# A change to a kernel

A Trainium2 kernel in Tile for eight cores. Each change is traced through the code before it is run; then its result is given, and at the end why.

## The inputs

From the reference program:

~~~python
D_MODEL = 2048
BATCH = 1
SEQ = 512
DEPTH = 1
M_HEADS = 4
M_DQK = 128
M_DV = 256
M_CHUNK = 128
GATE_CAP = 15.0
A_HEADS = 8
A_DH = 64
A_DV = 2 * A_DH
Q_BLOCK = 128
ROPE_THETA = 10000.0
D_FF = -(-8 * D_MODEL // (3 * 256)) * 256
N_BRANCH = 2
EPS = 1e-6
M_WIDTH = M_HEADS * M_DV
A_WIDTH = A_HEADS * A_DV
SPLIT_SIZES = (M_HEADS * M_DQK, M_HEADS * M_DQK, M_WIDTH, M_WIDTH, 4 * M_HEADS,
               A_HEADS * 2 * A_DH, A_HEADS * 2 * A_DH, A_WIDTH, N_BRANCH * D_MODEL)
D_IN = sum(SPLIT_SIZES)
IN_OFFSETS = tuple(int(o) for o in np.cumsum(SPLIT_SIZES)[:-1])
kernel_name = 'hybrid_mlstm_diffattn_encoder'
_first_inputs = setup_float32
_narrow_inputs = setup_float32
~~~

The reference program's inputs, by name, type and shape, before any split over the cores:

~~~text
x: bfloat16 [1, 512, 2048]
norm1_w: bfloat16 [1, 2048]
w_in: bfloat16 [1, 2048, 10256]
b_igate: bfloat16 [1, 2, 4]
b_fgate: bfloat16 [1, 2, 4]
b_branch_gate: bfloat16 [1, 4096]
mlstm_norm_w: bfloat16 [1, 1024]
lam_q1: bfloat16 [1, 64]
lam_k1: bfloat16 [1, 64]
lam_q2: bfloat16 [1, 64]
lam_k2: bfloat16 [1, 64]
attn_norm_w: bfloat16 [1, 128]
w_branch_m: bfloat16 [1, 1024, 2048]
w_branch_a: bfloat16 [1, 1024, 2048]
w_out: bfloat16 [1, 2048, 2048]
norm2_w: bfloat16 [1, 2048]
w_ffn_in: bfloat16 [1, 2048, 11264]
w_ffn_out: bfloat16 [1, 5632, 2048]
final_norm_w: bfloat16 [2048]
~~~

## The kernel

This version passes the check below. Parts that the changes do not touch are left out, as marked.

~~~python
import math
import ml_dtypes
import numpy as np
import concourse.bass as bass
import concourse.tile as tile
from concourse import mybir
BF = mybir.dt.bfloat16
F32 = mybir.dt.float32
A = mybir.AluOpType
AF = mybir.ActivationFunctionType
AX = mybir.AxisListType
ALL = ("core_a", "core_b", "hbm")
GROUPS = [list(range(8))]
EPS = 1e-6
T = 512
D = 2048
FF = 704
LAM_INIT = 0.8 - 0.6 * math.exp(0.0)
def input_shard_spec() -> dict[str, tuple]:
    return {
        "w_branch_m": (None, None, ALL),
        "w_branch_a": (None, None, ALL),
        "w_out": (None, None, ALL),
        "w_ffn_out": (None, None, ALL),
        "mlstm_norm_w": (None, ALL),
        "norm2_w": (None, ALL),
        "final_norm_w": (ALL,),
    }
def _consts():
    p = np.arange(128)
    ident = np.eye(128)
    perm = np.zeros((128, 128))
    perm[p ^ 32, p] = 1.0
    up = 1.0 * (p[:, None] <= p[None, :])
    lo = 1.0 * (p[:, None] >= p[None, :])
    cb = np.concatenate([perm, up, lo, 2.0 * ident, (1 - up) * 30000.0, (1 - lo) * 30000.0], 1)
    t = np.arange(T)
    inv = 10000.0 ** (-np.arange(0, 64, 2) / 64.0)
    ang = t[None, :] * inv[p % 32][:, None]
    sgn = np.where(p % 64 < 32, 1.0, -1.0)[:, None]
    cs = np.concatenate([np.cos(ang), np.sin(ang) * sgn], 1)
    return tuple(a.astype(ml_dtypes.bfloat16) for a in (ident, cb, cs))
def kernel(tc: tile.TileContext, ins: dict, outs: list) -> None:
    nc = tc.nc
    PE, DVE, ACT, POOL, SP = nc.tensor, nc.vector, nc.scalar, nc.gpsimd, nc.sync
    out = outs[0]
    x = ins["x"][0]
    w_in = ins["w_in"][0]
    id_np, cb_np, cs_np = _consts()
    id_d = nc.inline_tensor(id_np, name="c_id")
    cb_d = nc.inline_tensor(cb_np, name="c_bf")
    cs_d = nc.inline_tensor(cs_np, name="c_cs")
    from contextlib import ExitStack
    with ExitStack() as es:
        sb = es.enter_context(tc.sbuf_pool(name="sb", bufs=1))
        wk = es.enter_context(tc.sbuf_pool(name="wk", bufs=2))
        pa = es.enter_context(tc.psum_pool(name="pa", bufs=3))
        pb = es.enter_context(tc.psum_pool(name="pb", bufs=2))
        pc_ = es.enter_context(tc.psum_pool(name="pc", bufs=2))
        pd_ = es.enter_context(tc.psum_pool(name="pd", bufs=1))
        def acc(shape=(128, 512), dt=F32):
            return pa.tile(list(shape), dt, name="acc", tag="acc")
        def aux(shape=(128, 512), dt=F32):
            return pb.tile(list(shape), dt, name="aux", tag="aux")
        def sc(shape=(128, 512), dt=F32):
            return pc_.tile(list(shape), dt, name="sc", tag="sc")
        xv = x.rearrange("(c p) d -> p c d", p=128)
        xm = sb.tile([128, 4, 256], BF, name="xm")
        ACT.dma_start(out=xm[:], in_=xv[:, :, bass.ds(ACT.partition_id() * 256, 256)])
        ACT.preload_act_table_set("natural_log_exp_and_others")
        sync_dep = mybir.DependencyInfo(mybir.DependencyClass.Sync, mybir.DependencyReason.DATA)
        queue = []
        def load(out, in_, depth=3):
            i = SP.dma_start(out=out, in_=in_)
            if len(queue) >= depth:
                tc.add_manual_dep(i.ins, queue[-depth], sync_dep, reason="bound the loads in flight")
            queue.append(i.ins.name)
            return i
        ident = sb.tile([128, 128], BF, name="ident")
        SP.dma_start(out=ident[:], in_=id_d[:, :])
        xt = sb.tile([128, 4, D], BF, name="xt", tag="t1")
        def load_x(g):
            load(xt[:, :, g * 512 : (g + 1) * 512], xv[:, :, g * 512 : (g + 1) * 512])
        load_x(0)
        vr = sb.tile([16, 128], BF, name="vr")
        vr2 = sb.tile([16, 128], BF, name="vr2")
        DVE.memset(vr2[:], 0.0)
        SP.dma_start(out=vr[:], in_=ins["norm1_w"][0].rearrange("(k p) -> k p", p=128))
        load_x(1)
        pid = nc.sync.partition_id()
        hid = pid // 2
        wA = sb.tile([128, 6, 16, 128], BF, name="wA", tag="t4")
        wv = w_in.rearrange("(k p) c -> p k c", p=128)
        def load_w(i, off, depth=3):
            for h in range(2):
                load(wA[:, i, h * 8 : h * 8 + 8, :], wv[:, h * 8 : h * 8 + 8, bass.ds(off, 128)], depth)
        load_x(2)
        wg = sb.tile([128, 16, 16], BF, name="wg")
        SP.dma_start(out=wg[:], in_=wv[:, :, 3072:3088])
        load_x(3)
        gb = sb.tile([128, 2, 2, 4], BF, name="gb")
        SP.dma_start(out=gb[:, :, 0, :], in_=ins["b_igate"][0:1].rearrange("o d h -> o (d h)").to_broadcast([128, 8]))
        SP.dma_start(out=gb[:, :, 1, :], in_=ins["b_fgate"][0:1].rearrange("o d h -> o (d h)").to_broadcast([128, 8]))
        load_w(0, pid % 2 * 512 + hid * 128)
        cb = sb.tile([128, 768], BF, name="cb")
        SP.dma_start(out=cb[:], in_=cb_d[:, :])
        perm, ident2 = cb[:, 0:128], cb[:, 384:512]
        tri, mask = (cb[:, o : o + 256].rearrange("p (d t) -> p d t", d=2) for o in (128, 512))
        load_w(1, 3088 + pid * 128, depth=2)
        cs = sb.tile([128, 1024], BF, name="cs", tag="t10")
        SP.dma_start(out=cs[:], in_=cs_d[:, :])
        load_w(2, 4112 + pid * 128, depth=2)
        load_w(4, 1024 + pid * 128, depth=2)
        load_w(3, 5136 + pid * 128, depth=2)
        load_w(5, 2048 + pid * 128, depth=2)
        lamv = sb.tile([128, 4, 64], BF, name="lamv")
        for i, n in enumerate(("lam_q1", "lam_k1", "lam_q2", "lam_k2")):
            SP.dma_start(out=lamv[:, i, :], in_=ins[n][0:1, :].to_broadcast([128, 64]))
        mnw = sb.tile([128, 128], BF, name="mnw")
        SP.dma_start(out=mnw[:], in_=ins["mlstm_norm_w"][0:1, :].to_broadcast([128, 128]))
        SP.dma_start(out=vr2[0:2, :], in_=ins["norm2_w"][0].rearrange("(k p) -> k p", p=128))
        SP.dma_start(out=vr2[2:3, :], in_=ins["attn_norm_w"][0:1, :])
        for g in range(2):
            SP.dma_start(
                out=vr2[3 + 2 * g : 5 + 2 * g, :],
                in_=ins["b_branch_gate"][0][bass.ds(g * 2048 + pid * 256, 256)].rearrange("(k p) -> k p", p=128),
            )
        wgt = sb.tile([128, 2, 16, 256], BF, name="wgt", tag="t3")
        for g in range(2):
            for h in range(2):
                ks = slice(h * 8, h * 8 + 8)
                load(wgt[:, g, ks, :], wv[:, ks, bass.ds(6160 + g * 2048 + pid * 256, 256)])
        big = sb.tile([128, 12288], BF, name="big", tag="t13")
        mall = big[:, 0:4096].rearrange("p (r t) -> p r t", r=8)
        wb = big[:, 4096:8192].rearrange("p (g k c) -> p g k c", g=2, k=8)
        wo = big[:, 8192:12288].rearrange("p (k c) -> p k c", k=16)
        for g, n in ((1, "w_branch_a"), (0, "w_branch_m")):
            load(wb[:, g], ins[n][0].rearrange("(k p) c -> p k c", p=128))
        for h in range(2):
            ks = slice(h * 8, h * 8 + 8)
            load(wo[:, ks, :], ins["w_out"][0].rearrange("(k p) c -> p k c", p=128)[:, ks, :])
        fwb = sb.tile([128, 256], BF, name="fwb")
        SP.dma_start(out=fwb[:], in_=ins["final_norm_w"].rearrange("(o f) -> o f", o=1).to_broadcast([128, 256]))
        wfi = sb.tile([128, 16, 2 * FF], BF, name="wfi", tag="t12")
        fv = ins["w_ffn_in"][0].rearrange("(k p) c -> p k c", p=128)
        for kk in range(4):
            for g in range(2):
                load(
                    wfi[:, kk * 4 : kk * 4 + 4, g * FF : (g + 1) * FF],
                    fv[:, kk * 4 : kk * 4 + 4, bass.ds(g * 5632 + pid * FF, FF)],
                    2,
                )
        eng = mybir.EngineType
        region = es.enter_context(tc.manual_schedule(engines={eng.PE, eng.DVE, eng.Activation, eng.Pool}))
        onesq = sb.tile([128, 128], BF, name="onesq")
        DVE.memset(onesq[:], 1.0)
        warm = sb.tile([128, 512], BF, name="warm", tag="mq")
        DVE.memset(warm[:], 0.0)
        hv = DVE.partition_id() // 2
        onesf = sb.tile([128, 128], F32, name="onesf")
        DVE.memset(onesf[:], 1.0)
        onesb = onesq[:, 0:1]
        epsc = sb.tile([128, 4], F32, name="epsc")
        DVE.memset(epsc[:], EPS)
        nhalf = sb.tile([128, 4], F32, name="nhalf")
        DVE.memset(nhalf[:], -0.5)
        z4 = sb.tile([128, 4], F32, name="z4")
        DVE.memset(z4[:], 0.0)
        zero = sb.tile([1, T], F32, name="zero", tag="t8")
        DVE.memset(zero[:], 0.0)
        identf = sb.tile([128, 128], F32, name="identf")
        DVE.tensor_copy(identf[:], ident[:])
        def rsqrt_pool(t):
            n = t.shape[-1]
            POOL.tensor_tensor(out=t, in0=t, in1=epsc[:, :n], op=A.add)
            POOL.tensor_tensor(out=t, in0=t, in1=nhalf[:, :n], op=A.pow)
        vc = sb.tile([128, 48], F32, name="vc")
        def vec_cols(a, src):
            pv = aux((128, 16), BF)
            PE.transpose(pv[:], src[:], ident[0:16, 0:16])
            DVE.tensor_copy(vc[:, a : a + 16], pv[:])
        xT = sb.tile([128, 16, T], BF, name="xT", tag="t2")
        wp = pd_.tile([128, 512], F32, name="o", tag="o")
        for i in range(8):
            PE.matmul(wp[:], onesq[:], warm[:], start=i == 0, stop=i == 7)
        vec_cols(0, vr)
        sqm = sb.tile([128, 4], F32, name="sqm")
        for c in range(4):
            jk = wk.tile([128, 256], BF, name="jk", tag=f"gd{c % 2}")
            if c % 2:
                ACT.activation(jk[:], xm[:, c, :], AF.Square, accum_out=sqm[:, c : c + 1])
            else:
                DVE.tensor_tensor_reduce(
                    out=jk[:], in0=xm[:, c, :], in1=xm[:, c, :], scale=1.0, scalar=0.0, op0=A.mult, op1=A.add, accum_out=sqm[:, c : c + 1]
                )
        sqall = sb.tile([128, 8, 4], F32, name="sqall")
        with tc.collective(replica_groups=GROUPS, shared_outs=[sqall[:]], sems=1, stream="ex") as cc:
            inc = cc.remote_dma_broadcast_einops(sqall[:], sqm[:], remote_sem=cc.sems[0], repeat="R p f -> S p R f")
            cc.wait_inc(cc.sems[0], inc, acquire=[sqall[:]])
        pG = acc((128, 4, 16))
        def transposed(ks):
            for k in ks:
                pt = (aux, sc)[k % 2]((128, 4, 128), BF)
                for c in range(4):
                    PE.transpose(pt[:, c, :], xt[:, c, k * 128 : (k + 1) * 128], ident[:])
                pt_ = pt[:].rearrange("p c t -> p (c t)")
                if k % 4 in (0, 2):
                    ACT.activation(xT[:, k, :], pt_, AF.Copy, scale=vc[:, k : k + 1])
                else:
                    DVE.tensor_scalar(out=xT[:, k, :], in0=pt_, scalar1=vc[:, k : k + 1], scalar2=None, op0=A.mult)
        def gate_mm(ks):
            for k in ks:
                for c in range(4):
                    PE.matmul(
                        pG[:, c, :], xT[:, k, c * 128 : (c + 1) * 128], wg[:, k, :], start=k == 0 and c == 0, stop=k == 15 and c == 3
                    )
        transposed(range(0, 4))
        transposed(range(4, 8))
        transposed(range(8, 12))
        gate_mm(range(0, 12))
        r1 = sb.tile([128, 4], F32, name="r1")
        DVE.reduce_sum(r1[:], sqall[:].rearrange("p r c -> p c r"), axis=AX.X)
        ACT.activation(r1[:], r1[:], AF.Ln, scale=1.0 / D, bias=epsc[:, 0:1])
        ACT.activation(r1[:], r1[:], AF.Exp, scale=-0.5)
        transposed(range(12, 16))
        r1h = sb.tile([128, 4], F32, name="r1h")
        DVE.tensor_scalar(out=r1h[:], in0=r1[:], scalar1=0.5, scalar2=None, op0=A.mult)
        gate_mm(range(12, 16))
        def row_bcast(dst, cols):
            n = cols.shape[-1]
            pr = aux((128, n * 128))
            for c in range(n):
                dg = wk.tile([128, 128], F32, name="dg")
                DVE.tensor_scalar(out=dg[:], in0=identf[:], scalar1=cols[:, c : c + 1], scalar2=None, op0=A.mult)
                PE.matmul(pr[:, c * 128 : (c + 1) * 128], onesf[:], dg[:], start=True, stop=True)
            ACT.copy(dst, pr[:])
        def proj_rows(i, evac):
            ps = acc()
            for k in range(16):
                PE.matmul(ps[:], wA[:, i, k, :], xT[:, k, :], start=k == 0, stop=k == 15)
                if k < 15:
                    yield
            yield evac(ps)
        def steps(g, n):
            for _ in range(n):
                r = next(g)
            return r
        G = sb.tile([128, 4, 16], F32, name="G")
        DVE.tensor_tensor(out=G[:], in0=pG[:], in1=r1[:].unsqueeze(2).to_broadcast([128, 4, 16]), op=A.mult)
# ... lines 250 to 255 left out
        g4 = sb.tile([128, 4, 4], F32, name="g4")
        DVE.tensor_copy(
            g4[:].unsqueeze(3), G[:].rearrange("p c (dg h) -> p c dg h", h=4)[:, :, :, bass.ds(hv, 1)]
        )
        DVE.tensor_scalar(out=g4[:], in0=g4[:], scalar1=600.0, scalar2=None, op0=A.min)
        ge = sb.tile([128, 4, 4], F32, name="ge")
        ACT.activation(ge[:], g4[:], AF.Exp, scale=2.0 / 15.0)
        mqk = sb.tile([128, T], BF, name="mqk", tag="mqk")
        r1b = sb.tile([128, T], F32, name="r1b")
        def evac_mqk(ps):
            DVE.tensor_tensor(out=mqk[:], in0=ps[:], in1=r1b[:], op=A.mult)
# ... lines 267 to 270 left out
        DVE.tensor_scalar(out=ge[:], in0=ge[:], scalar1=1.0, scalar2=None, op0=A.add)
        DVE.reciprocal(ge[:], ge[:])
        DVE.tensor_scalar(out=ge[:], in0=ge[:], scalar1=-30.0, scalar2=15.0, op0=A.mult, op1=A.add)
        ge4 = ge[:].rearrange("p c (d g) -> p c d g", g=2)
        nlf = sb.tile([128, 2, 4], F32, name="nlf")
        ACT.activation(nlf[:].rearrange("p d c -> p c d"), ge4[:, :, :, 1], AF.Exp, scale=-1.0)
        ACT.activation(nlf[:], nlf[:], AF.Ln, bias=1.0)
        def split(src, shape, name):
            hl = sb.tile([128, 2, *shape], BF, name=name)
            DVE.tensor_copy(hl[:, 0], src)
            DVE.tensor_tensor(out=hl[:, 1], in0=src, in1=hl[:, 0], op=A.subtract)
            return hl
        ne = sb.tile([128, 2, 2, 4], F32, name="ne")
# ... lines 284 to 286 left out
        DVE.tensor_tensor(out=ne[:, 1], in0=ne[:, 1], in1=nlf[:], op=A.subtract)
        nh = split(ne[:], (2, 2, 4), "nh")
        steps(gq, 7)
        pcu = aux((128, 2, 4))
        for d in range(2):
            for part in range(2):
                PE.matmul(pcu[:, d, :], tri[:, d, :], nh[:, part, 0, d, :], start=d == 0 and part == 0, stop=False)
                PE.matmul(pcu[:, d, :], onesq[:], nh[:, part, 1, d, :], start=False, stop=d == 1 and part == 1)
        cum = sb.tile([128, 2, 4], F32, name="cum")
        DVE.tensor_copy(cum[:], pcu[:])
        av = sb.tile([128, 2, 4], F32, name="av")
        DVE.tensor_tensor(out=av[:], in0=cum[:], in1=ge4[:, :, :, 0].rearrange("p c d -> p d c"), op=A.add)
        ah = split(av[:], (2, 4), "ah")
        steps(gq, 2)
        with tc.collective(replica_groups=GROUPS, shared_outs=[mall], sems=1, stream="eq") as cc:
            inc = cc.remote_dma_broadcast_einops(mall, mqk[:], remote_sem=cc.sems[0], repeat="R p f -> S p R f")
            cc.wait_inc(cc.sems[0], inc, acquire=[mall])
        csr = sb.tile([128, 2, T], BF, name="csr", tag="t6")
        def evac_raw(ps):
            raw = wk.tile([128, T], BF, name="raw", tag="e0")
            ACT.copy(raw[:], ps[:])
            return raw
        ga = proj_rows(1, evac_raw)
        steps(ga, 2)
        mrow = sb.tile([1, 2, T], BF, name="mrow")
        prs = []
        for d in range(2):
            pr = aux((1, T))
            for c in range(4):
                for part in range(2):
                    PE.matmul(
                        pr[:, c * 128 : (c + 1) * 128],
                        ah[:, part, d, c : c + 1],
                        ident[:],
                        start=c == 0 and part == 0,
                        stop=c == 3 and part == 1,
# ... lines 323 to 329 left out
        WP = sb.tile([128, 4, 4, T], BF, name="WP", tag="t1")
        Wd = []
        for d in range(2):
            pm = sc()
            PE.matmul(pm[:], onesq[0:1, :], mrow[:, d, :], start=True, stop=True)
            md = aux((128, 4, 128))
            PE.matmul(md[:], onesq[0:1, :], mrow[:, d, :], start=True, stop=False)
            PE.matmul(md[:], ident[:], mask[:, d, :].unsqueeze(1).to_broadcast([128, 4, 128]), start=False, stop=True)
            W = WP[:, d]
            for i in range(4):
                ACT.activation(W[:, i, i * 128 : (i + 1) * 128], md[:, i, :], AF.Exp, scale=-1.0, bias=av[:, d, i : i + 1])
                lo_, hi_ = ((i + 1) * 128, T) if d == 0 else (0, i * 128)
                if hi_ > lo_:
                    ACT.activation(W[:, i, lo_:hi_], pm[:, lo_:hi_], AF.Exp, scale=-1.0, bias=av[:, d, i : i + 1])
            Wd.append(W)
            if d == 0:
                steps(ga, 2)
        raw = steps(ga, 8)
        mq = sb.tile([128, T], BF, name="mq")
        mk_ = sb.tile([128, T], BF, name="mk")
        P = [WP[:, 2 + d] for d in range(2)]
        def pair_qk():
            DVE.tensor_copy(mq[:].unsqueeze(1), mall[:, bass.ds(hv * 2, 1), :])
            DVE.tensor_scalar(
                out=mk_[:].unsqueeze(1), in0=mall[:, bass.ds(hv * 2 + 1, 1), :], scalar1=128.0**-0.5, scalar2=None, op0=A.mult
            )
        def mlstm_s(i):
            s = aux()
            PE.matmul(s[:], mk_[:, i * 128 : (i + 1) * 128], mq[:], start=True, stop=True)
            DVE.tensor_tensor(out=P[0][:, i, i * 128 :], in0=s[:, i * 128 :], in1=Wd[0][:, i, i * 128 :], op=A.mult)
            DVE.tensor_tensor(out=P[1][:, i, : (i + 1) * 128], in0=s[:, : (i + 1) * 128], in1=Wd[1][:, i, : (i + 1) * 128], op=A.mult)
        def rotate(raw):
            t1 = wk.tile([128, T], BF, name="rt", tag="e1")
            DVE.tensor_tensor(out=t1[:], in0=raw[:], in1=csr[:, 0, :], op=A.mult)
            t2 = wk.tile([128, T], BF, name="ru", tag="p1")
            DVE.tensor_tensor(out=t2[:], in0=raw[:], in1=csr[:, 1, :], op=A.mult)
            return t1, t2
        psum = {}
        def rotated(i, t):
            pr = psum["ro"] = sc()
            PE.matmul(pr[:], ident[:], t[0][:], start=True, stop=False)
            PE.matmul(pr[:], perm, t[1][:], start=False, stop=True)
        def rot_out(i):
            ro = sb.tile([128, T], BF, name=f"ro{i}", tag=("junk", "junk2")[i - 1])
            ACT.copy(ro[:], psum["ro"][:])
            return ro
        tq = rotate(raw)
        gk = proj_rows(2, evac_raw)
        steps(gk, 4)
        pf = aux((128, 2, 4))
        for d in range(2):
            for c in range(4):
                PE.matmul(pf[:, d, c : c + 1], mrow[:, d, c * 128 : (c + 1) * 128], onesq[0:1, 0:1], start=d == 0 and c == 0, stop=d == 1 and c == 3)
        fl = sb.tile([128, 2, 4], F32, name="fl")
        DVE.tensor_tensor(out=fl[:], in0=cum[:], in1=pf[:], op=A.subtract)
# ... lines 385 to 397 left out
        lj = sb.tile([128, 2, 64], F32, name="lj")
        ls = sb.tile([128, 2], F32, name="ls")
        le = sb.tile([128, 2], F32, name="le")
        nlam = sb.tile([128, 1], F32, name="nlam")
        n2h, bh = vc[:, 32:34], vc[:, 36:40]
        anws = sb.tile([128, 1], F32, name="anws")
        def lam():
            for i in range(2):
                DVE.tensor_tensor(out=lj[:, i, :], in0=lamv[:, 2 * i, :], in1=lamv[:, 2 * i + 1, :], op=A.mult)
            DVE.reduce_sum(ls[:], lj[:], axis=AX.X)
            ACT.activation(le[:], ls[:], AF.Exp)
            DVE.scalar_tensor_tensor(out=nlam[:], in0=le[:, 1:2], scalar=-LAM_INIT, in1=le[:, 0:1], op0=A.add, op1=A.subtract)
        def vcd():
            DVE.tensor_copy(vc[:, 16:32], psum["vc"][:])
            DVE.tensor_scalar(out=anws[:], in0=vc[:, 18:19], scalar1=1.0 - LAM_INIT, scalar2=None, op0=A.mult)
            DVE.tensor_scalar(out=n2h, in0=vc[:, 16:18], scalar1=0.5, scalar2=None, op0=A.mult)
            DVE.tensor_scalar(out=bh, in0=vc[:, 19:23], scalar1=0.5, scalar2=None, op0=A.mult)
        haT = sb.tile([128, T], BF, name="haT")
        hmT = sb.tile([128, T], BF, name="hmT")
        probs, ro_k = {}, []
        def score(c, m):
            s = psum["s", c, m] = sc()
            kT = ro_k[0]
            PE.matmul(s[:], qT[64 * m : 64 * m + 64, c * 128 : c * 128 + 128], kT[64 * m : 64 * m + 64, :], start=True, stop=True)
        def row_max(c, m):
            mx = wk.tile([128, 1], F32, name=f"mx{m}")
            nm = wk.tile([128, 1], F32, name=f"nm{m}")
            DVE.reduce_max(mx[:], psum["s", c, m][:], axis=AX.X)
            DVE.tensor_scalar(out=nm[:], in0=mx[:], scalar1=-0.125, scalar2=None, op0=A.mult)
            probs["nm", c, m] = nm
        def soft(c, m):
            if m == 0:
                probs["den", c] = wk.tile([128, 2], F32, name="den")
            e = probs["e", c, m] = wk.tile([128, T], BF, name=f"e{m}")
            den = probs["den", c]
            ACT.activation(
                e[:], psum["s", c, m][:], AF.Exp, scale=0.125, bias=probs["nm", c, m][:], accum_out=den[:, m : m + 1]
            )
        def att_dg(c):
            rr = wk.tile([128, 2], F32, name="rr")
            DVE.reciprocal(rr[:], probs["den", c][:])
            DVE.tensor_tensor(out=rr[:, 1:2], in0=rr[:, 1:2], in1=nlam[:], op=A.mult)
            dgs = probs["dg", c] = wk.tile([128, 2, 128], BF, name="dgs")
            for m in range(2):
                DVE.tensor_scalar(out=dgs[:, m, :], in0=ident[:], scalar1=rr[:, m : m + 1], scalar2=None, op0=A.mult)
        def att_pt(c):
            pt = psum["pt", c] = aux((128, 4, 128))
            for m in range(2):
                for k in range(4):
                    PE.matmul(
                        pt[:, k, :],
                        probs["e", c, m][:, k * 128 : (k + 1) * 128],
                        probs["dg", c][:, m, :],
                        start=k == 0 and m == 0,
                        stop=k == 3 and m == 1,
                    )
        def att_pc(c):
            pT = probs["pT", c] = wk.tile([128, 4, 128], BF, name="pT")
            ACT.copy(pT[:], psum["pt", c][:])
        def att_o(c):
            if c % 2 == 0:
                psum["o", c // 2] = pd_.tile([128, 2, 128], F32, name="o", tag="o")
            for k in range(4):
                PE.matmul(
                    psum["o", c // 2][:, c % 2, :],
                    probs["pT", c][:, k, :],
                    va[:, k, :],
                    start=k == 0 and c % 2 == 0,
                    stop=k == 3 and c % 2 == 1,
                )
        def norm_stats(hf):
            o = psum["o", hf]
            sso = probs["sso", hf] = wk.tile([128, 2], F32, name="sso")
            for i in range(2):
                oj = wk.tile([128, 128], F32, name="oj")
                ACT.activation(oj[:], o[:, i, :], AF.Square, scale=128.0**-0.5, accum_out=sso[:, i : i + 1])
            ob = probs["ob", hf] = wk.tile([128, 2, 128], BF, name="ob")
            ACT.copy(ob[:], o[:])
        def norm_diag(hf):
            probs["on", hf] = [wk.tile([128, 128], BF, name=f"on{i}") for i in range(2)]
            for i in range(2):
                DVE.tensor_scalar(
                    out=probs["on", hf][i][:], in0=ident[:], scalar1=probs["sso", hf][:, i : i + 1], scalar2=None, op0=A.mult
                )
        def norm_mm(hf):
            ot = psum["ot", hf] = aux((128, 2, 128))
            for i in range(2):
                PE.matmul(ot[:, i, :], probs["ob", hf][:, i, :], probs["on", hf][i][:], start=i == 0, stop=i == 1)
        def norm_out(hf):
            dst = haT[:, hf * 256 : hf * 256 + 256].rearrange("p (i t) -> p i t", i=2)
            DVE.tensor_scalar(out=dst, in0=psum["ot", hf][:], scalar1=anws[:], scalar2=None, op0=A.mult)
        def gather_h(i, hf, src):
            dst, sem = halls[:, i, hf], hx.sems[2 * i + hf]
            inc = hx.remote_dma_broadcast_einops(dst, src[:, hf * 256 : hf * 256 + 256], remote_sem=sem, repeat="R p f -> S p R f")
            hx.wait_inc(sem, inc, acquire=[dst])
        rsm = sb.tile([128, 4], F32, name="rsm")
        def hm_sum():
            DVE.tensor_tensor(
                out=rsm[:].unsqueeze(1),
                in0=ssall[:, bass.ds(hv * 2, 1), :],
                in1=ssall[:, bass.ds(hv * 2 + 1, 1), :],
                op=A.add,
            )
        def hm_gate():
            DVE.tensor_scalar(out=mnh[:], in0=mnw[:], scalar1=0.5, scalar2=None, op0=A.mult)
            for j in range(4):
                DVE.scalar_tensor_tensor(out=sg[:, j, :], in0=sg[:, j, :], scalar=1.0, in1=mnh[:], op0=A.add, op1=A.mult)
            for j in range(4):
                DVE.scalar_tensor_tensor(
                    out=hg[:, j, :], in0=hs[:, j, :], scalar=rsm[:, j : j + 1], in1=sg[:, j, :], op0=A.mult, op1=A.mult
                )
        def hm_mm():
            ht = psum["ht"] = aux((128, 4, 128), BF)
            for j in range(4):
                PE.transpose(ht[:, j, :], hg[:, j, :], ident[:])
        def hm_out():
            ACT.copy(hmT[:], psum["ht"][:].rearrange("p j t -> p (j t)"))
        mnh = sb.tile([128, 128], BF, name="mnh")
        vm = sb.tile([128, 4, 128], BF, name="vm")
        sg = sb.tile([128, 4, 128], F32, name="sg", tag="t7")
        va = sb.tile([128, 4, 128], BF, name="va")
        def independent():
            for i in (4, 3, 5):
                ps = psum["proj", i] = acc((128, 4, 128))
                for k in range(16):
                    for c in range(4):
                        PE.matmul(
                            ps[:, c, :], xT[:, k, c * 128 : (c + 1) * 128], wA[:, i, k, :], start=k == 0 and c == 0, stop=k == 15 and c == 3
                        )
                    yield
            for g_ in range(8):
                t0, j, g = g_ // 4 * 256, g_ // 2 % 2, 1 - g_ % 2
                ps = psum["gate", g_] = acc((128, 256))
                for k in range(16):
                    PE.matmul(ps[:], wgt[:, g, k, j * 128 : (j + 1) * 128], xT[:, k, t0 : t0 + 256], start=k == 0, stop=k == 15)
                    if k % 2:
                        yield
        def tok_out(dst, i):
            DVE.tensor_tensor(out=dst[:], in0=psum["proj", i][:], in1=r1[:].unsqueeze(2).to_broadcast([128, 4, 128]), op=A.mult)
        def o_tanh():
            for c in range(4):
                ACT.activation(sg[:, c, :], psum["proj", 5][:, c, :], AF.Tanh, scale=r1h[:, c : c + 1])
        def gate_norm(g_):
            ps, t0 = psum["gate", g_], g_ // 4 * 256
            DVE.tensor_tensor(out=ps[:], in0=ps[:], in1=r1b[:, t0 : t0 + 256], op=A.mult)
        def gate_tanh(g_):
            t0, j, g = g_ // 4 * 256, g_ // 2 % 2, 1 - g_ % 2
            ACT.activation(
                th[:, g, j, t0 : t0 + 256], psum["gate", g_][:], AF.Tanh, scale=0.5, bias=bh[:, 2 * g + j : 2 * g + j + 1]
            )
        pieces = independent()
        def fill(n):
            for _ in range(n):
                next(pieces)
        hs = sb.tile([128, 4, 128], F32, name="hs", tag="t9")
        hg = sb.tile([128, 4, 128], BF, name="hg")
        ssm = sb.tile([128, 4], F32, name="ssm")
        ssall = sb.tile([128, 8, 4], F32, name="ssall")
        rd = sb.tile([128, 2, 4], F32, name="rd")
        def mlstm_num():
            num = psum["num"] = [acc((128, 4, 128)) for _ in range(2)]
            dn = psum["dn"] = aux((128, 2, 4))
            for j in range(4):
                for d in range(2):
                    blocks = range(j + 1) if d == 0 else range(j, 4)
                    for i in blocks:
                        w = P[d][:, i, j * 128 : (j + 1) * 128]
                        last = j == 3 and i == 3
                        PE.matmul(num[d][:, j, :], w, vm[:, i, :], start=j == 0 and i == 0, stop=last)
                        PE.matmul(dn[:, d, j : j + 1], w, onesb, start=j == 0 and d == 0 and i == 0, stop=last and d == 1)
        def mlstm_den():
            DVE.tensor_copy(rd[:], psum["dn"][:])
            DVE.scalar_tensor_tensor(out=rd[:], in0=rd[:], scalar=-1.0, in1=rd[:], op0=A.mult, op1=A.max)
            DVE.tensor_tensor(out=rd[:], in0=rd[:], in1=fl[:], op=A.max)
            DVE.reciprocal(rd[:], rd[:])
        def mlstm_fwd():
            for j in range(4):
                ACT.activation(hs[:, j, :], psum["num"][0][:, j, :], AF.Copy, scale=rd[:, 0, j : j + 1])
        def mlstm_bwd():
            for j in range(4):
                DVE.scalar_tensor_tensor(
                    out=hs[:, j, :], in0=psum["num"][1][:, j, :], scalar=rd[:, 1, j : j + 1], in1=hs[:, j, :], op0=A.mult, op1=A.add
                )
        def mlstm_ss():
            for j in range(4):
                hj = wk.tile([128, 128], F32, name="hj")
                ACT.activation(hj[:], hs[:, j, :], AF.Square, scale=1.0 / 16.0, accum_out=ssm[:, j : j + 1])
            inc = hx.remote_dma_broadcast_einops(ssall[:], ssm[:], remote_sem=hx.sems[4], repeat="R p f -> S p R f")
            hx.wait_inc(hx.sems[4], inc, acquire=[ssall[:]])
        def vc_mm():
            psum["vc"] = aux((128, 16), BF)
            PE.transpose(psum["vc"][:], vr2[:], ident[0:16, 0:16])
        th = sb.tile([128, 2, 2, T], BF, name="th", tag="th")
        hx = h_exchange = halls = None
        def open_exchange():
            nonlocal hx, h_exchange, halls
            halls = sb.tile([128, 2, 2, 8, 256], BF, name="halls", tag="t1")
            h_exchange = tc.collective(replica_groups=GROUPS, shared_outs=[halls[:], ssall[:]], sems=5, stream="eh")
            hx = h_exchange.__enter__()
        def send_m():
            for hf in range(2):
                gather_h(0, hf, hmT)
        ops = {
            "lam": lam, "vc": vc_mm, "vcd": vcd, "rotk": lambda: rotated(2, tk), "rok": lambda: ro_k.append(rot_out(2)),
            "vm": lambda: tok_out(vm, 4), "va": lambda: tok_out(va, 3), "sg": o_tanh, "open": open_exchange,
            "num": mlstm_num, "den": mlstm_den, "hf": mlstm_fwd, "hb": mlstm_bwd, "ss": mlstm_ss,
            "rsa": hm_sum, "rsp": lambda: rsqrt_pool(rsm[:]), "hmd": hm_gate, "ht": hm_mm, "hmt": hm_out, "gm": send_m,
        }
        one = {
            "dg": att_dg, "pt": att_pt, "pc": att_pc, "o": att_o, "ns": norm_stats, "on": norm_diag, "ot": norm_mm,
            "np": lambda h: rsqrt_pool(probs["sso", h][:]), "ha": norm_out, "ga": lambda h: gather_h(1, h, haT),
            "ge": gate_norm, "gt": gate_tanh, "f": fill,
        }
        two = {"s": score, "rm": row_max, "ex": soft}
        order = """
            f6 lam rotk vc f1 rok vcd f2 s00 s01 rm00 f3 rm01 f1 ex00 f3 ex01 s10 vm s11 dg0 num open rm10 rm11 ex10
            pt0 den ex11 s20 f1 pc0 rm20 s21 f1 hf f1 dg1 f2 ex20 f1 rm21 pt1 s30 hb pc1 f2 ex21 f2 rm30 ss f1 s31 f1
            dg2 f2 ex30 rm31 pt2 f1 pc2 f2 ex31 va f3 dg3 o0 o1 f1 ns0 pt3 rsa f1 pc3 np0 o2 f1 o3 f1 rsp ns1 f1 on0
# ... lines 616 to 618 left out
        for step in order.split():
# ... lines 620 to 623 left out
            elif name in two:
                two[name](int(arg[0]), int(arg[1]))
            else:
                one[name](int(arg))
        h_exchange.__exit__(None, None, None)
        def gates(g_):
            fill(8)
            gate_norm(g_)
            gate_tanh(g_)
        yall = sb.tile([128, 2, 8, 2, 256], BF, name="yall", tag="t4")
        x2r = sb.tile([128, 2, T], BF, name="x2r", tag="t10")
        ssx = sb.tile([128, 2, 8, 2], F32, name="ssx")
        x2h = {0: big[:, 0:4096].rearrange("p (r j t) -> p r j t", r=8, j=2)}
        def branches(hf):
            t0 = hf * 256
            ysend = sb.tile([128, 2, 256], BF, name=f"ys{hf}", tag=f"ys{hf}")
            for j in range(2):
                gated = []
                for g in (1, 0):
# ... lines 643 to 645 left out
                    gd = wk.tile([128, 256], BF, name=f"gd{g}", tag=f"e{g}")
                    DVE.scalar_tensor_tensor(out=gd[:], in0=th[:, g, j, t0 : t0 + 256], scalar=1.0, in1=ps[:], op0=A.add, op1=A.mult)
                    gated.append(gd)
                DVE.tensor_tensor(out=ysend[:, j, :], in0=gated[0][:], in1=gated[1][:], op=A.add)
            with tc.collective(replica_groups=GROUPS, shared_outs=[yall[:, hf]], sems=1, stream=f"e2{hf}") as cc:
                inc = cc.remote_dma_broadcast_einops(yall[:, hf], ysend[:], remote_sem=cc.sems[0], repeat="R p j f -> S p R j f")
                cc.wait_inc(cc.sems[0], inc, acquire=[yall[:, hf]])
        def w_out(hf):
            t0 = hf * 256
            xs = sb.tile([128, 2, 256], BF, name=f"xs{hf}", tag=f"ys{hf}")
            s2 = sb.tile([128, 2, 256], BF, name=f"s2{hf}", tag="mqk")
            for j in range(2):
                ps = acc((128, 256))
                for c in range(2):
                    PE.matmul(ps[:, c * 128 : (c + 1) * 128], xm[:, hf * 2 + c, j * 128 : (j + 1) * 128], ident2, start=c == 0, stop=False)
                for k in range(16):
                    PE.matmul(ps[:], wo[:, k, j * 128 : (j + 1) * 128], yall[:, hf, k // 2, k % 2, :], start=False, stop=k == 15)
                DVE.tensor_scalar(out=xs[:, j, :], in0=ps[:], scalar1=n2h[:, j : j + 1], scalar2=None, op0=A.mult)
                ACT.activation(s2[:, j, :], ps[:], AF.Square, scale=0.5 * D**-0.5)
                DVE.tensor_scalar(out=x2r[:, j, t0 : t0 + 256], in0=ps[:], scalar1=0.5, scalar2=None, op0=A.mult)
            with tc.collective(replica_groups=GROUPS, shared_outs=[x2h[hf]], sems=1, stream=f"e3{hf}") as cc:
                inc = cc.remote_dma_broadcast_einops(x2h[hf], xs[:], remote_sem=cc.sems[0], repeat="R p j f -> S p R j f")
                cc.wait_inc(cc.sems[0], inc, acquire=[x2h[hf]])
            return s2
        def sum_squares(hf, s2):
            pq = aux((128, 2))
            ssend = sb.tile([128, 2], F32, name=f"ssend{hf}")
            for j in range(2):
                for c in range(2):
                    PE.matmul(pq[:, c : c + 1], s2[:, j, c * 128 : (c + 1) * 128], onesb, start=j == 0 and c == 0, stop=j == 1 and c == 1)
            DVE.tensor_copy(ssend[:], pq[:])
            with tc.collective(replica_groups=GROUPS, shared_outs=[ssx[:, hf]], sems=1, stream=f"es{hf}") as cc:
                inc = cc.remote_dma_broadcast_einops(ssx[:, hf], ssend[:], remote_sem=cc.sems[0], repeat="R p f -> S p R f")
                cc.wait_inc(cc.sems[0], inc, acquire=[ssx[:, hf]])
        hid_t = sb.tile([128, 2, 6, 256], BF, name="hidT", tag="t8")
        rs2b = sb.tile([128, T], F32, name="rs2b", tag="t7")
        def norm2(hf):
            r2 = sb.tile([128, 2], F32, name=f"r2{hf}")
            DVE.reduce_sum(r2[:], ssx[:, hf].rearrange("p r c -> p c r"), axis=AX.X)
            rsqrt_pool(r2[:])
            row_bcast(rs2b[:, hf * 256 : hf * 256 + 256], r2[:])
        def ffn_mm(hf, j):
            def rhs(k):
                return x2h[hf][:, k // 2, k % 2, :]
# ... lines 690 to 700 left out
        def ffn_act(hf, j, p):
# ... lines 702 to 705 left out
            g_ = wk.tile([128, 256], F32, name="fg", tag="e0")
            u_ = wk.tile([128, 256], BF, name="fu", tag="p1")
            tg = wk.tile([128, 256], BF, name="ft", tag="e1")
# ... lines 709 to 713 left out
        def send_hidden(hf, ha, q):
            if q < 3:
                j0, j1 = ((0, 2), (2, 4), (4, 5))[q]
                dst = ha[:, j0 * 2048 : j1 * 2048].rearrange("p (r j f) -> p r j f", r=8, f=256)
                with tc.collective(replica_groups=GROUPS, shared_outs=[dst], sems=1, stream=f"e4{hf}{q}") as cc:
                    inc = cc.remote_dma_broadcast_einops(
                        dst, hid_t[:, hf, j0:j1, :], remote_sem=cc.sems[0], repeat="R p j f -> S p R j f"
                    )
                    cc.wait_inc(cc.sems[0], inc, acquire=[dst])
                return
            tail = ha[:, 10240:11264].rearrange("p (i f) -> p i f", f=256)
            with tc.collective(replica_groups=GROUPS, shared_outs=[tail], sems=1, stream=f"e4{hf}3") as cc:
# ... lines 726 to 730 left out
                )
                cc.wait_inc(cc.sems[0], inc, acquire=[tail])
        branches(0)
        gates(4)
# ... lines 735 to 740 left out
        x2h[1] = sb.tile([128, 8, 2, 256], BF, name="x2b", tag="t2")[:]
# ... lines 742 to 745 left out
        after = ffn_act(0, 1, p1)
        s21 = w_out(1)
        wfo = sb.tile([128, 44, 256], BF, name="wfo", tag="t3")
        fo = ins["w_ffn_out"][0]
        for r in range(8):
            i = load(wfo[:, r * 5 : r * 5 + 5, :], fo[r * FF : r * FF + 640, :].rearrange("(j p) c -> p j c", p=128))
            if r == 0:
                tc.add_manual_dep(i.ins, after.ins.name, sync_dep, reason="leave the links to the exchanges")
# ... lines 754 to 761 left out
        hA = sb.tile([128, 44 * 256], BF, name="hA", tag="t4")
# ... lines 763 to 768 left out
        hB = sb.tile([128, 44 * 256], BF, name="hB", tag="t13")
# ... lines 770 to 775 left out
        def koff(j, r):
            q, base, n = ((0, 0, 2), (0, 0, 2), (2, 4096, 2), (2, 4096, 2), (4, 8192, 1))[j]
            return base + (r * n + j - q) * 256
        ks = [(koff(j, r), r * 5 + j) for q in ((0, 1), (2, 3), (4,)) for r in range(8) for j in q]
        ks += [(10240 + i * 256, 40 + i) for i in range(4)]
        tail = sb.tile([128, 4, 8 * 130 + D // 2], F32, name="tail", tag="t12")
        for c in range(4):
# ... lines 783 to 789 left out
            snd = wk.tile([128, 130], F32, name="snd", tag="pT")
            ssf = snd[:, 128:129]
            fj = wk.tile([128, 256], BF, name="fj", tag="p")
# ... lines 793 to 795 left out
            with tc.collective(replica_groups=GROUPS, shared_outs=[gat], sems=1, stream=f"e5{c}") as cc:
                inc = cc.remote_dma_broadcast_einops(gat[:, :, 0:129], snd[:, 0:129], remote_sem=cc.sems[0], repeat="R p f -> S p R f")
                cc.wait_inc(cc.sems[0], inc, acquire=[gat])
            fr = wk.tile([128, 1], F32, name="fr")
            DVE.reduce_sum(fr[:], gat[:, :, 128:129].rearrange("p r o -> p (r o)"), axis=AX.X)
# ... lines 801 to 810 left out
~~~

## The check

Each version is built for the chip and then run in the instruction-level simulator with its race detector on. The run must end, and the outputs must be finite and agree with the reference within bounds. A version can fail by a data race, a semaphore race, a deadlock, NaN or inf, wrong values, a read of memory that it has not written, or a refusal by the build. The simulator fills memory that was never written with NaN and refuses most reads of bytes that still belong to an earlier tile. Tile gives a tile its slot at its first write; tiles of one tag take their slots in the order in which the code first writes them, while other ready work may be reordered; a deadlock over slots is found when the kernel is built. The race detector takes semaphore waits and drains, with what follows from them, as order. Queue order serves between TensorE's matmuls and transposes, except in the row-tile case below; on another engine it does not order a compute instruction's write after an earlier compute instruction's read, whatever the distance. It also counts as data races, when nothing orders them, two engines on one PSUM bank and 32-partition quadrant, reads included; two matmuls from different row tiles of one tiling mode into one bank and quadrant; and two Pool instructions in which different Q7 cores both read or both write the same 16 partitions, the cores being counted from each operand's start partition. A wait on an engine's compute instruction covers its earlier compute instructions. Most reads of SBUF or PSUM bytes last written under another tensor's name are refused, padding included.

## Change 1, to the kernel above

~~~diff
--- before.py
+++ after.py
@@ -18,6 +18,8 @@
 LAM_INIT = 0.8 - 0.6 * math.exp(0.0)
 def input_shard_spec() -> dict[str, tuple]:
     return {
+        "x": (None, None, ALL),
+        "norm1_w": (None, ALL),
         "w_branch_m": (None, None, ALL),
         "w_branch_a": (None, None, ALL),
         "w_out": (None, None, ALL),
@@ -64,9 +66,13 @@
             return pb.tile(list(shape), dt, name="aux", tag="aux")
         def sc(shape=(128, 512), dt=F32):
             return pc_.tile(list(shape), dt, name="sc", tag="sc")
-        xv = x.rearrange("(c p) d -> p c d", p=128)
         xm = sb.tile([128, 4, 256], BF, name="xm")
-        ACT.dma_start(out=xm[:], in_=xv[:, :, bass.ds(ACT.partition_id() * 256, 256)])
+        SP.dma_start(out=xm[:], in_=x.rearrange("(c p) d -> p c d", p=128))
+        ident = sb.tile([128, 128], BF, name="ident")
+        ACT.dma_start(out=ident[:], in_=id_d[:, :])
+        vr = sb.tile([2, 128], BF, name="vr")
+        vr2 = sb.tile([16, 128], BF, name="vr2")
+        ACT.dma_start(out=vr[:], in_=ins["norm1_w"][0].rearrange("(k p) -> k p", p=128))
         ACT.preload_act_table_set("natural_log_exp_and_others")
         sync_dep = mybir.DependencyInfo(mybir.DependencyClass.Sync, mybir.DependencyReason.DATA)
         queue = []
@@ -76,32 +82,20 @@
                 tc.add_manual_dep(i.ins, queue[-depth], sync_dep, reason="bound the loads in flight")
             queue.append(i.ins.name)
             return i
-        ident = sb.tile([128, 128], BF, name="ident")
-        SP.dma_start(out=ident[:], in_=id_d[:, :])
-        xt = sb.tile([128, 4, D], BF, name="xt", tag="t1")
-        def load_x(g):
-            load(xt[:, :, g * 512 : (g + 1) * 512], xv[:, :, g * 512 : (g + 1) * 512])
-        load_x(0)
-        vr = sb.tile([16, 128], BF, name="vr")
-        vr2 = sb.tile([16, 128], BF, name="vr2")
-        DVE.memset(vr2[:], 0.0)
-        SP.dma_start(out=vr[:], in_=ins["norm1_w"][0].rearrange("(k p) -> k p", p=128))
-        load_x(1)
+        wv = w_in.rearrange("(r j p) c -> j p r c", j=2, p=128)
+        wg = sb.tile([128, 16, 16], BF, name="wg")
+        for h in range(2):
+            SP.dma_start(out=wg[:, h * 8 : h * 8 + 8, :], in_=wv[h, :, :, 3072:3088])
         pid = nc.sync.partition_id()
         hid = pid // 2
         wA = sb.tile([128, 6, 16, 128], BF, name="wA", tag="t4")
-        wv = w_in.rearrange("(k p) c -> p k c", p=128)
         def load_w(i, off, depth=3):
             for h in range(2):
-                load(wA[:, i, h * 8 : h * 8 + 8, :], wv[:, h * 8 : h * 8 + 8, bass.ds(off, 128)], depth)
-        load_x(2)
-        wg = sb.tile([128, 16, 16], BF, name="wg")
-        SP.dma_start(out=wg[:], in_=wv[:, :, 3072:3088])
-        load_x(3)
+                load(wA[:, i, h * 8 : h * 8 + 8, :], wv[h, :, :, bass.ds(off, 128)], depth)
+        load_w(0, pid % 2 * 512 + hid * 128, depth=1)
         gb = sb.tile([128, 2, 2, 4], BF, name="gb")
         SP.dma_start(out=gb[:, :, 0, :], in_=ins["b_igate"][0:1].rearrange("o d h -> o (d h)").to_broadcast([128, 8]))
         SP.dma_start(out=gb[:, :, 1, :], in_=ins["b_fgate"][0:1].rearrange("o d h -> o (d h)").to_broadcast([128, 8]))
-        load_w(0, pid % 2 * 512 + hid * 128)
         cb = sb.tile([128, 768], BF, name="cb")
         SP.dma_start(out=cb[:], in_=cb_d[:, :])
         perm, ident2 = cb[:, 0:128], cb[:, 384:512]
@@ -129,7 +123,7 @@
         for g in range(2):
             for h in range(2):
                 ks = slice(h * 8, h * 8 + 8)
-                load(wgt[:, g, ks, :], wv[:, ks, bass.ds(6160 + g * 2048 + pid * 256, 256)])
+                load(wgt[:, g, ks, :], wv[h, :, :, bass.ds(6160 + g * 2048 + pid * 256, 256)])
         big = sb.tile([128, 12288], BF, name="big", tag="t13")
         mall = big[:, 0:4096].rearrange("p (r t) -> p r t", r=8)
         wb = big[:, 4096:8192].rearrange("p (g k c) -> p g k c", g=2, k=8)
@@ -154,6 +148,7 @@
         region = es.enter_context(tc.manual_schedule(engines={eng.PE, eng.DVE, eng.Activation, eng.Pool}))
         onesq = sb.tile([128, 128], BF, name="onesq")
         DVE.memset(onesq[:], 1.0)
+        DVE.memset(vr2[:], 0.0)
         warm = sb.tile([128, 512], BF, name="warm", tag="mq")
         DVE.memset(warm[:], 0.0)
         hv = DVE.partition_id() // 2
@@ -175,15 +170,32 @@
             POOL.tensor_tensor(out=t, in0=t, in1=epsc[:, :n], op=A.add)
             POOL.tensor_tensor(out=t, in0=t, in1=nhalf[:, :n], op=A.pow)
         vc = sb.tile([128, 48], F32, name="vc")
-        def vec_cols(a, src):
-            pv = aux((128, 16), BF)
-            PE.transpose(pv[:], src[:], ident[0:16, 0:16])
-            DVE.tensor_copy(vc[:, a : a + 16], pv[:])
         xT = sb.tile([128, 16, T], BF, name="xT", tag="t2")
+        sqall = sb.tile([128, 8, 4], F32, name="sqall")
+        ex = tc.collective(replica_groups=GROUPS, shared_outs=[xT[:], sqall[:]], sems=3, stream="ex")
+        cc = ex.__enter__()
+        def gather(i, dst, src):
+            inc = cc.remote_dma_broadcast_einops(dst, src, remote_sem=cc.sems[i], repeat="R p f -> S p R f")
+            cc.wait_inc(cc.sems[i], inc, acquire=[dst])
         wp = pd_.tile([128, 512], F32, name="o", tag="o")
-        for i in range(8):
-            PE.matmul(wp[:], onesq[:], warm[:], start=i == 0, stop=i == 7)
-        vec_cols(0, vr)
+        def warm_up(n):
+            for i in range(n):
+                PE.matmul(wp[:], onesq[:], warm[:], start=i == 0, stop=i == n - 1)
+        warm_up(4)
+        pv = aux((128, 2), BF)
+        PE.transpose(pv[:], vr[:], ident[0:2, 0:2])
+        DVE.tensor_copy(vc[:, 0:2], pv[:])
+        xs_ = sb.tile([128, 2, T], BF, name="xs_", tag="t1")
+        for j in range(2):
+            pt = sc((128, 4, 128), BF)
+            for c in range(4):
+                PE.transpose(pt[:, c, :], xm[:, c, j * 128 : (j + 1) * 128], ident[:])
+            pt_ = pt[:].rearrange("p c t -> p (c t)")
+            if j:
+                ACT.activation(xs_[:, j, :], pt_, AF.Copy, scale=vc[:, j : j + 1])
+            else:
+                DVE.tensor_scalar(out=xs_[:, j, :], in0=pt_, scalar1=vc[:, j : j + 1], scalar2=None, op0=A.mult)
+            gather(j, xT[:, j * 8 : j * 8 + 8, :], xs_[:, j, :])
         sqm = sb.tile([128, 4], F32, name="sqm")
         for c in range(4):
             jk = wk.tile([128, 256], BF, name="jk", tag=f"gd{c % 2}")
@@ -193,44 +205,28 @@
                 DVE.tensor_tensor_reduce(
                     out=jk[:], in0=xm[:, c, :], in1=xm[:, c, :], scale=1.0, scalar=0.0, op0=A.mult, op1=A.add, accum_out=sqm[:, c : c + 1]
                 )
-        sqall = sb.tile([128, 8, 4], F32, name="sqall")
-        with tc.collective(replica_groups=GROUPS, shared_outs=[sqall[:]], sems=1, stream="ex") as cc:
-            inc = cc.remote_dma_broadcast_einops(sqall[:], sqm[:], remote_sem=cc.sems[0], repeat="R p f -> S p R f")
-            cc.wait_inc(cc.sems[0], inc, acquire=[sqall[:]])
+        gather(2, sqall[:], sqm[:])
+        ex.__exit__(None, None, None)
+        warm_up(8)
         pG = acc((128, 4, 16))
-        def transposed(ks):
-            for k in ks:
-                pt = (aux, sc)[k % 2]((128, 4, 128), BF)
-                for c in range(4):
-                    PE.transpose(pt[:, c, :], xt[:, c, k * 128 : (k + 1) * 128], ident[:])
-                pt_ = pt[:].rearrange("p c t -> p (c t)")
-                if k % 4 in (0, 2):
-                    ACT.activation(xT[:, k, :], pt_, AF.Copy, scale=vc[:, k : k + 1])
-                else:
-                    DVE.tensor_scalar(out=xT[:, k, :], in0=pt_, scalar1=vc[:, k : k + 1], scalar2=None, op0=A.mult)
         def gate_mm(ks):
             for k in ks:
                 for c in range(4):
                     PE.matmul(
                         pG[:, c, :], xT[:, k, c * 128 : (c + 1) * 128], wg[:, k, :], start=k == 0 and c == 0, stop=k == 15 and c == 3
                     )
-        transposed(range(0, 4))
-        transposed(range(4, 8))
-        transposed(range(8, 12))
-        gate_mm(range(0, 12))
+        gate_mm(range(0, 16))
         r1 = sb.tile([128, 4], F32, name="r1")
         DVE.reduce_sum(r1[:], sqall[:].rearrange("p r c -> p c r"), axis=AX.X)
         ACT.activation(r1[:], r1[:], AF.Ln, scale=1.0 / D, bias=epsc[:, 0:1])
         ACT.activation(r1[:], r1[:], AF.Exp, scale=-0.5)
-        transposed(range(12, 16))
         r1h = sb.tile([128, 4], F32, name="r1h")
         DVE.tensor_scalar(out=r1h[:], in0=r1[:], scalar1=0.5, scalar2=None, op0=A.mult)
-        gate_mm(range(12, 16))
         def row_bcast(dst, cols):
             n = cols.shape[-1]
             pr = aux((128, n * 128))
             for c in range(n):
-                dg = wk.tile([128, 128], F32, name="dg")
+                dg = wk.tile([128, 128], F32, name="dg", bufs=4)
                 DVE.tensor_scalar(out=dg[:], in0=identf[:], scalar1=cols[:, c : c + 1], scalar2=None, op0=A.mult)
                 PE.matmul(pr[:, c * 128 : (c + 1) * 128], onesf[:], dg[:], start=True, stop=True)
             ACT.copy(dst, pr[:])
~~~

### Trace

1. Hunks in the diff's order.
 - Spec: `x` and `norm1_w` become sharded, so a core sees x as [512, 256] and the norm weight as [1, 256].
 - Head: `xm` is loaded by SP from all of the local x. `ident` and `vr` ([2,128]) move to the ACT queue.
 - Loads: `xt`, `load_x`, the old `vr` load and the early `DVE.memset(vr2[:], 0.0)` go. `wv` becomes "j p r c", `wg` comes in two pieces, and `load_w` indexes `wv[h]`.
 - `wgt` loads use `wv[h, :, :, ...]`.
 - `DVE.memset(vr2[:], 0.0)` reappears after `onesq`.
 - `vec_cols` goes. A collective "ex" with three semaphores is opened over `xT` and `sqall`. Two transposed column blocks go through `xs_` (tag t1) into `xT`.
 - `sqm` is sent through semaphore 2, `warm_up` runs twice, and `gate_mm` runs once over 16 k. `dg` gets `bufs=4`.

2. Shapes of the sharded inputs. `x.rearrange("(c p) d -> p c d", p=128)` on [512, 256] gives [128, 4, 256], the shape of `xm`. Previously each core took columns pid*256 on; a shard over ALL gives the same columns. `norm1_w[0]` has 256 values, hence [2,128], the shape of `vr`. Later readers of `xm`, in `w_out`, index `hf * 2 + c` up to 3 and columns up to 256. These agree.

3. Does the contraction order match between `xT` and the weights? `gather(j, xT[:, j * 8 : j * 8 + 8, :], xs_[:, j, :])` puts rank r's block j at k = j*8 + r, so row p of k holds feature r*256 + j*128 + p. `wv = w_in.rearrange("(r j p) c -> j p r c", j=2, p=128)` has row r*256 + j*128 + p at [j, p, r]. The first trip k=0 is r=0, j=0 on both sides; k=9 is r=1, j=1, features 384 to 511; k=15 is r=7, j=1, features 1920 to 2047. `wg`, `wA` and `wgt` all fill slots h*8 to h*8+7 from `wv[h]`. The permutation is consistent in each printed product.

4. Scale columns. `PE.transpose(pv[:], vr[:], ident[0:2, 0:2])` takes 2 partitions to [128, 2] in bf16. PSUM takes a 2-byte transpose's output as aligned pairs, and two elements from the tile's start form one word. `vc[:, 0:2]` is then written and only `vc[:, j]` with j of 0 and 1 is read. Of the former columns 2 to 15 no printed line reads any; `vcd` writes 16 to 31 itself.

5. Slots. Tag t1 is first written by `xs_` (2 KiB), then `WP` and `halls` (16 KiB each), in code order, and `WP` waits for the broadcasts that read `xs_`. Two `sc` tiles fill the two pc slots, and `pv` takes one aux slot. `wp` is a matmul target only, with two groups by one engine in one bank, each beginning with `start`. `dg` grows by two buffers of 512 bytes, 1 KiB. No slot cycle appears.

6. Semaphores of "ex". `sems=3` and `gather` uses indices 0, 1 and 2 once each; each `wait_inc` has its own semaphore and acquires its own destination. The reads in `gate_mm` touch `xT`, whose halves are acquired under 0 and 1; `reduce_sum` reads `sqall`, acquired under 2. `load_w(0, ..., depth=1)` meets an empty queue on its first trip, so no dependency; on the second `queue[-1]` is the first half. That is a chain without a cycle.

7. The moved memset. Who writes `vr2`, and in what order? In the old code `DVE.memset(vr2[:], 0.0)` stood directly under the tile calls, before every load of `vr2`. Three groups of loads follow later in unchanged lines: `out=vr2[0:2, :]` from `norm2_w`, `out=vr2[2:3, :]` from `attn_norm_w`, and `out=vr2[3 + 2 * g : 5 + 2 * g, :]` from `b_branch_gate`, rows 3 to 6. These stand after `mnw` and before `wgt`. The diff does not move them.

8. The new memset stands after `DVE.memset(onesq[:], 1.0)`, past the `manual_schedule` line, hence past all `vr2` loads and past the `wfi` loads. It covers `vr2[:]`, all 16 rows. Could the scheduler run it ahead of the loads? Dependencies are tracked write after write in the traced order, so the memset waits for the four DMAs and then clears rows 0 to 6. The order is enforced, so this is not a race. Could it hang? The loads ahead of these DMAs on SP wait only for earlier loads and go to first-time slots, so DVE is only held up.

9. Is `vr2` loaded again before its read? The reader is `vc_mm`: `PE.transpose(psum["vc"][:], vr2[:], ident[0:16, 0:16])`. No printed line between rewrites it. So `vcd` copies zeros into `vc[:, 16:32]`: `anws` = 0, `n2h` = 0, `bh` = 0.

10. Consequences. `norm_out` multiplies by `anws[:]`, so `haT` is all zero and the attention branch sends zeros. `gate_tanh` loses its bias. In `w_out`, `xs[:, j, :]` is multiplied by `n2h`, so `x2h` is zero on each core, and the FFN products are taken over zeros. Does this make a NaN? The squares `s2` come from `ps`, not from `xs`, so `rsqrt_pool` in `norm2` sees a positive sum plus EPS; `sso` comes from `o`, also untouched. Zeros are finite and written memory. The unseen part of `ffn_act` gets zero inputs; its lines are left out, but nothing printed divides by them.

11. Remaining places. Plain loads on SP and ACT, the `tensor_scalar` reading bf16 from PSUM and the ACT copy with a pointer scale are legal uses. `wv[h, :, :, 3072:3088]` is three-dimensional, and the partitions of `wg` come from its leading dim.

12. Weighing. The layout change, the gathers and the slots close. The memset of `vr2` after its loads is certain on every schedule: norm2 weight, attention norm weight and gate biases become zero, which removes the attention branch and the FFN's contribution. The forecast is a run that ends, with finite outputs that are far from the reference.

Verdict before the run: it gives wrong values (chance of passing: 4 in 100).

### Result

The version was refused by the build.

~~~text
ValueError: Not enough space for pool "wk" with 18.5 kb per partition, max_allocated=0 in MemoryType.SB. There was 18.0625 kb per partition left
Pool allocated at kernel.py:69
~~~

## Trying a fix

Pool "wk" needs 18.5 kb per partition and 18.0625 kb is left, 0.4375 kb too little. Among the printed tiles of "wk", only `dg` grows: a [128, 128] F32 tile takes 512 bytes, so `bufs=4` instead of the pool's two adds 1 kb to 17.5 kb. In "sb", `vr` keeps 256 bytes per partition, and tag t1 stays at the 16 kb of `WP`. Step 5 counts the 1 kb but never sets it against the room. Three buffers take 18.0 kb and keep most of the deeper rotation, so only the count changes. Steps 7 to 9 hold a second fault, which the refusal hid: the moved `DVE.memset(vr2[:], 0.0)` clears loaded rows. It has to stand before the `vr2` loads again, under the tile's line.

~~~diff
--- before.py
+++ after.py
@@ -73,4 +73,5 @@
         vr = sb.tile([2, 128], BF, name="vr")
         vr2 = sb.tile([16, 128], BF, name="vr2")
+        DVE.memset(vr2[:], 0.0)
         ACT.dma_start(out=vr[:], in_=ins["norm1_w"][0].rearrange("(k p) -> k p", p=128))
         ACT.preload_act_table_set("natural_log_exp_and_others")
@@ -149,5 +150,4 @@
         onesq = sb.tile([128, 128], BF, name="onesq")
         DVE.memset(onesq[:], 1.0)
-        DVE.memset(vr2[:], 0.0)
         warm = sb.tile([128, 512], BF, name="warm", tag="mq")
         DVE.memset(warm[:], 0.0)
@@ -227,5 +227,5 @@
             pr = aux((128, n * 128))
             for c in range(n):
-                dg = wk.tile([128, 128], F32, name="dg", bufs=4)
+                dg = wk.tile([128, 128], F32, name="dg", bufs=3)
                 DVE.tensor_scalar(out=dg[:], in0=identf[:], scalar1=cols[:, c : c + 1], scalar2=None, op0=A.mult)
                 PE.matmul(pr[:, c * 128 : (c + 1) * 128], onesf[:], dg[:], start=True, stop=True)
~~~

With three buffers "wk" needs 18.0 kb of 18.0625 kb, which leaves 64 bytes; the narrow margin is the main risk to the build. Four diagonals over three slots only make the fourth wait for the first matmul. The early memset makes the `vr2` loads wait for DVE, which waits for nothing there, so zeros stay only in rows 7 to 15. The open collective over `xT` has not yet run and may hide another fault, but its slots and counts close. Chance of passing: 85 in 100.

The patched version passed the check.

The run confirms that `wk` fits with three `dg` buffers and that the patched version passes; it was not run on a chip. The patch cures the fault and gives up one of the two added buffers, so a fourth diagonal waits for the first matmul. The memset's return to its old place rests on steps 7 to 9, since no run tested that hunk alone. The printed lines show no other place to mend.

## Why change 1 failed

The rule is that a pool without `offset=` tiles takes its tags' largest tiles times their buffers, and that all SBUF pools open at the same time have to fit in one partition together. The printed `wk` tiles give the total before the change:
- `gd0`, `gd1`, `dg`, `dgs`, `oj`, `ob`, `hj` and `p` take 8 KiB.
- `e0`, `e1`, `p1` and `pT` take 8 KiB.
- `on0`, `on1` and eight small padded tags take 1.5 KiB.

The pool's default of two buffers protected it until then.

On a chip. The build refuses this version, so no program exists and nothing reaches a chip.

The trace in hindsight. Step 5 went wrong. It wrote "`dg` grows by two buffers of 512 bytes, 1 KiB. No slot cycle appears." and checked for a cycle only. No step formed a total.

The printed code allowed one. The printed `sb` tiles, each tag at its largest tile, come to 194336 bytes. The Trainium skill's SBUF page puts the usable space of a partition at about 208 KiB, 212992 bytes, which leaves at most 18656. Four `dg` buffers bring `wk` to 18944 bytes, so it cannot fit, whatever the left-out lines add. Three bring it to 18432 bytes, and the patched version builds.

Steps 7 to 10 found a second fault: the memset of `vr2` placed after its loads. The code supports it, but the build stopped before anything ran, and no run shows its result alone. The patched version does not have it. Step 12 went wrong: it held that the slots close and forecast a run that ends, without placing the build's space check first.

To carry over. When a change adds buffers, a tag or a larger tile in a nearly full kernel, add up that pool and the other SBUF pools open at the same time in bytes, each tag at its largest tile. Count a removed tile as a saving only as far as no other tile keeps its tag at that size or larger.
